# A change to a kernel

A Trainium2 kernel in Tile. Each change is traced through the code before it is run; then its result is given, and at the end why.

## The inputs

From the reference program:

~~~python
D_MODEL = 1024
BATCH = 1
SEQ = 4096
DEPTH = 1
A_DK = 128
A_DV = 128
A_HEADS = D_MODEL // (2 * A_DV)
CONV_K = 4
B_DK = 128
B_DV = 128
B_HEADS = D_MODEL // (2 * B_DV)
ROPE_BASE = 10000.0
CHUNK = 64
N_GROUPS = 8
EXPERTS_PER_GROUP = 8
N_EXPERTS = N_GROUPS * EXPERTS_PER_GROUP
TOP_K = 2
D_EXPERT = 256
EPS = 1e-6
A_QK = A_HEADS * A_DK
A_V = A_HEADS * A_DV
A_CONV = 2 * A_QK + A_V
B_QK = B_HEADS * B_DK
B_V = B_HEADS * B_DV
D_MIX = A_V + B_V
IN_SIZES = (A_QK, A_QK, A_V, A_V, A_HEADS, A_HEADS, B_QK, B_QK, B_V, B_V)
D_IN = sum(IN_SIZES)
kernel_name = "hybrid_deltanet_retention_hmoe"
_drawn_inputs = setup_inputs
def setup_inputs(seed: int = 0) -> dict:
    key = jax.random.key(seed)
    ks = jax.random.split(key, 20)
    f32 = jnp.float32
    def nrm(k, shape, scale):
        return jax.random.normal(k, shape, f32) * scale
    def gain(k, shape):
        return 1.0 + 0.02 * jax.random.normal(k, shape, f32)
    x = nrm(ks[0], (BATCH, SEQ, D_MODEL), 1.0)
    attn_norm = gain(ks[1], (DEPTH, D_MODEL))
    w_in = nrm(ks[2], (DEPTH, D_MODEL, D_IN), D_MODEL ** -0.5)
    conv_a = nrm(ks[3], (DEPTH, CONV_K, A_CONV), CONV_K ** -0.5)
    a_log = jnp.log(jax.random.uniform(ks[4], (DEPTH, A_HEADS), f32, 1.0, 16.0))
    dt = jnp.exp(jax.random.uniform(ks[5], (DEPTH, A_HEADS), f32, math.log(1e-3), math.log(1e-1)))
    dt_bias = dt + jnp.log(-jnp.expm1(-dt))
    norm_a = gain(ks[6], (DEPTH, A_DV))
    norm_b = gain(ks[7], (DEPTH, B_V))
    w_out = nrm(ks[8], (DEPTH, D_MIX, D_MODEL), D_MIX ** -0.5)
    ffn_norm = gain(ks[9], (DEPTH, D_MODEL))
    w_router_group = nrm(ks[10], (DEPTH, D_MODEL, N_GROUPS), D_MODEL ** -0.5)
    w_router_expert = nrm(ks[11], (DEPTH, D_MODEL, N_EXPERTS), D_MODEL ** -0.5)
    w_gate = nrm(ks[12], (DEPTH, N_EXPERTS, D_MODEL, D_EXPERT), D_MODEL ** -0.5)
    w_up = nrm(ks[13], (DEPTH, N_EXPERTS, D_MODEL, D_EXPERT), D_MODEL ** -0.5)
    w_down = nrm(ks[14], (DEPTH, N_EXPERTS, D_EXPERT, D_MODEL), D_EXPERT ** -0.5)
    final_norm = gain(ks[15], (D_MODEL,))
    return {"x": x, "attn_norm": attn_norm, "w_in": w_in, "conv_a": conv_a,
            "a_log": a_log, "dt_bias": dt_bias, "norm_a": norm_a, "norm_b": norm_b,
            "w_out": w_out, "ffn_norm": ffn_norm, "w_router_group": w_router_group,
            "w_router_expert": w_router_expert, "w_gate": w_gate, "w_up": w_up,
            "w_down": w_down, "final_norm": final_norm}
def setup_inputs(seed=0):
    import zlib
    import numpy as np
    out = dict(_drawn_inputs(seed))
    spreads = {}
    factors = {'norm_a': 14.963, 'norm_b': 15.061, 'final_norm': 8.196, 'ffn_norm': 5.98}
    for name, (base, spread) in spreads.items():
        noise = np.random.default_rng([zlib.crc32(name.encode()), seed]).standard_normal(out[name].shape)
        drawn = base * np.exp(spread * noise) if base else spread * noise
        out[name] = jnp.asarray(drawn.astype(out[name].dtype))
    for name, factor in factors.items():
        out[name] = (out[name] * factor).astype(out[name].dtype)
    return out
~~~

## The kernel

This version passes the check below. Parts that the changes do not touch are left out, as marked.

~~~python
import math
from contextlib import ExitStack
import numpy as np
import concourse.bass as bass
import concourse.tile as tile
from concourse import mybir
F32 = mybir.dt.float32
F32R = mybir.dt.float32r
BF = mybir.dt.bfloat16
I32 = mybir.dt.int32
AF = mybir.ActivationFunctionType
OP = mybir.AluOpType
PSUM = bass.MemoryType.PSUM
DRAM = bass.MemoryType.DRAM
P = 128
D = 1024
KC = D // P
T = 512
NT = T // P
EPS = 1e-6
HA = 4
DK = 128
GA, BA = 1536, 2048
QB, KB, VB, GB = 2056, 2568, 3080, 3592
NEXP, NGRP, EPG, DE = 64, 8, 8, 256
LEVELS = (1, 2, 4, 8, 16, 32, 64)
C_ID, C_UT, C_ONE, C_NEG = 0, 128, 256, 384
C_LV = 512
C_CV = C_LV + 128 * len(LEVELS)
C_EF = C_CV + 4
C_CB = C_EF + 4
C_N = C_CB + 512
def constants(S):
    i = np.arange(P)
    J, I = np.meshgrid(i, i, indexing="ij")
# ... lines 36 to 53 left out
    return c.astype(np.float32), rope
def rows(ap, off, pat):
    return bass.AP(tensor=ap.tensor, offset=ap.offset + off, ap=pat)
def mixer(tc, x, attn_norm, w_in, conv_a, a_log, dt_bias, norm_a, norm_b, cst, rope, mixed):
    nc = tc.nc
    S = x.shape[-2]
    DIN = w_in.shape[-1]
    with ExitStack() as ctx:
        cp = ctx.enter_context(tc.tile_pool(name="c", bufs=1))
        wp = ctx.enter_context(tc.tile_pool(name="w", bufs=2))
        xp = ctx.enter_context(tc.tile_pool(name="x", bufs=2))
        hp = ctx.enter_context(tc.tile_pool(name="h", bufs=1))
        gp = ctx.enter_context(tc.tile_pool(name="g", bufs=2))
        sp = ctx.enter_context(tc.tile_pool(name="s", bufs=2))
        pacc = ctx.enter_context(tc.tile_pool(name="pa", bufs=2, space=PSUM))
        ptr = ctx.enter_context(tc.tile_pool(name="pt", bufs=2, space=PSUM))
        psm = ctx.enter_context(tc.tile_pool(name="ps", bufs=4, space=PSUM))
        C = cp.tile([P, C_N], F32, name="cst")
# ... lines 72 to 76 left out
        prow = cp.tile([56, P], F32, name="prow")
        nc.sync.dma_start(prow[:48], rows(conv_a, 0, [[P, 48], [1, P]]))
        nc.sync.dma_start(prow[48:56], rows(attn_norm, 0, [[P, 8], [1, P]]))
        pcol = cp.tile([P, 56], F32, name="pcol")
        pp = ptr.tile([P, 512], F32, name="tr")
        nc.tensor.transpose(pp[:, :56], prow, ident[:56, :56])
        nc.vector.tensor_copy(pcol, pp[:, :56])
        nrow = cp.tile([P, 128 + 512 + 8], F32, name="nrow")
# ... lines 85 to 89 left out
        nega = cp.tile([P, 4], F32, name="nega")
# ... lines 91 to 93 left out
        ex = cp.tile([P, 16], F32, name="ex")
        nc.gpsimd.memset(ex[:, 0:8], -0.5)
        nc.gpsimd.memset(ex[:, 8:16], 0.5)
        halo = cp.tile([P, 12, 3], F32, name="halo")
        nc.gpsimd.memset(halo, 0.0)
        Sa = cp.tile([P, 4, P], F32, name="Sa")
        nc.gpsimd.memset(Sa, 0.0)
        Sb = cp.tile([P, 4, P], F32, name="Sb")
        nc.gpsimd.memset(Sb, 0.0)
        hh = hp.tile([P, KC, T], F32R, name="hh")
        hl = hp.tile([P, KC, T], F32R, name="hl")
        def load_w(c0, n):
            wh = wp.tile([P, KC, 264], F32R, name="wh")
            wl = wp.tile([P, KC, 264], F32R, name="wl")
            for k in range(KC):
                if k % 4 == 0:
                    raw = wp.tile([P, 4, 264], F32, name="wraw")
                    nc.sync.dma_start(raw[:, :, :n], rows(w_in, c0 + k * P * DIN, [[DIN, P], [P * DIN, 4], [1, n]]))
                sc = pcol[:, 48 + k:49 + k]
                nc.scalar.activation(wh[:, k, :n], raw[:, k % 4, :n], AF.Copy, scale=sc)
                nc.vector.scalar_tensor_tensor(wl[:, k, :n], raw[:, k % 4, :n], sc, wh[:, k, :n].bitcast(F32),
                                               op0=OP.mult, op1=OP.subtract)
            return wh, wl
        def proj_t(w, cc):
            wh, wl = w
            a = pacc.tile([P, T], F32, name="acc")
            for k in range(KC):
                s = slice(cc * P, cc * P + P)
                nc.tensor.matmul(a, wh[:, k, s], hh[:, k, :], start=(k == 0), stop=False)
                nc.tensor.matmul(a, wh[:, k, s], hl[:, k, :], start=False, stop=False)
                nc.tensor.matmul(a, wl[:, k, s], hh[:, k, :], start=False, stop=(k == KC - 1))
            return a
        def proj_n(w, tt, n):
            wh, wl = w
            a = pacc.tile([P, T], F32, name="acc")
            for k in range(KC):
                s = slice(tt * P, tt * P + P)
                nc.tensor.matmul(a[:, :n], hh[:, k, s], wh[:, k, :n], start=(k == 0), stop=False)
                nc.tensor.matmul(a[:, :n], hh[:, k, s], wl[:, k, :n], start=False, stop=False)
                nc.tensor.matmul(a[:, :n], hl[:, k, s], wh[:, k, :n], start=False, stop=(k == KC - 1))
            return a
        def silu_gate(a, nrm, n):
            th = gp.tile([P, 256], F32, name="th", bufs=1)
            nc.scalar.activation(th, a[:, :256], AF.Tanh, scale=0.5)
            gs = gp.tile([P, 256], F32, name="gs", bufs=8)
            nc.vector.scalar_tensor_tensor(gs, th, 1.0, a[:, :256], op0=OP.add, op1=OP.mult)
            nc.gpsimd.tensor_mul(gs.rearrange("p (a b) -> p a b", a=n), gs.rearrange("p (a b) -> p a b", a=n), nrm)
            return gs
        def norm_out(po, e, gs, t0, col):
            ss = sp.tile([P, 2], F32, name="ss", bufs=4)
            jk = sp.tile([P, P], BF, name="jk", bufs=2)
            for i in range(2):
                nc.scalar.activation(jk, po[:, i], AF.Square, accum_out=ss[:, i:i + 1])
            nc.vector.scalar_tensor_tensor(ss, ss, 1.0 / P, e, op0=OP.mult, op1=OP.add)
            nc.gpsimd.tensor_tensor(ss, ss, ex[:, 0:2], op=OP.pow)
            m = sp.tile([P, 2, P], F32, name="mx", bufs=3)
            for i in range(2):
                nc.vector.scalar_tensor_tensor(m[:, i], po[:, i], ss[:, i:i + 1], gs[:, i * P:i * P + P],
                                               op0=OP.mult, op1=OP.mult)
            nc.sync.dma_start(mixed[t0:t0 + P, col:col + 256], m.rearrange("p a b -> p (a b)"))
        for sb in range(S // T):
            t0 = sb * T
            st = sp.tile([P, 8], F32, name="st")
            for i in range(NT):
                xi = xp.tile([P, D], F32, name="xi", bufs=2)
                nc.sync.dma_start(xi, rows(x, (t0 + i * P) * D, [[D, P], [1, D]]))
                jx = gp.tile([P, D], BF, name="cv", bufs=1)
# ... lines 161 to 164 left out
                for q in range(2):
                    tr = ptr.tile([P, 4, P], F32, name="tr")
# ... lines 167 to 172 left out
            for pr in (1, 0):
# ... lines 174 to 176 left out
                if pr:
                    ba = gp.tile([P, NT, 8], F32, name="ba")
# ... lines 179 to 183 left out
                if pr:
                    co = gp.tile([P, 14, 16], F32, name="co")
                    v = lambda i: co[:, i]
                    v3 = lambda i: co[:, i].rearrange("p (a b) -> p a b", a=4)
                    BETA, GC, NEGC, EGC, DEC, ELAST = range(6)
                    TMP = 6
# ... lines 190 to 210 left out
                    pg = psm.tile([P, 512], F32, name="sm")
# ... lines 212 to 219 left out
                for wi, c0 in ((0, 0), (1, 512), (2, 1024)):
                    w = load_w(c0 + 256 * pr, 256)
                    if wi == 0:
                        qk = gp.tile([P, 2, 2, T], F32, name="qk")
                    elif wi == 2:
                        vt = gp.tile([P, 2, T], F32, name="vt", bufs=1)
                    for cc in range(2):
                        ch = wi * 4 + 2 * pr + cc
                        a = proj_t(w, cc)
                        xin = gp.tile([P, T + 3], F32, name="xin", bufs=2)
# ... lines 230 to 233 left out
                        cv = gp.tile([P, T], F32, name="cv", bufs=1)
# ... lines 235 to 242 left out
def gdn_pair(tc, sb, pr, co, gs, qkv, vt, L):
    nc = tc.nc
    sp, gp, ptr, psm, ex, Sa = L["sp"], L["gp"], L["ptr"], L["psm"], L["ex"], L["Sa"]
    ident, neg, C, norm_out = L["ident"], L["neg"], L["C"], L["norm_out"]
    BETA, GC, NEGC, EGC, DEC, ELAST = range(6)
# ... lines 248 to 250 left out
    tk = gp.tile([P, 6, 8], F32, name="tk")
    SSK, SSQ, RKI, BK, VS, EQ = range(6)
    kd = gp.tile([P, 2, NT, P], F32, name="kd", bufs=1)
    vr = gp.tile([P, 2, NT, P], F32, name="vr", bufs=1)
    jk = sp.tile([P, P], BF, name="jk", bufs=2)
    for i, h in enumerate(hs):
        tr = ptr.tile([P, NT, P], F32, name="tr")
# ... lines 258 to 262 left out
        tr = ptr.tile([P, NT, P], F32, name="tr")
# ... lines 264 to 276 left out
    at, qd, am = [], [], []
    for i, h in enumerate(hs):
        tr = ptr.tile([P, NT, P], F32, name="tr")
# ... lines 280 to 283 left out
        tr = ptr.tile([P, NT, P], F32, name="tr")
        for c in range(NT):
            nc.tensor.transpose(tr[:, c], col(GC, c, h).to_broadcast([P, P]), ident)
        E = gp.tile([P, NT, P], F32, name="E", bufs=1)
# ... lines 288 to 290 left out
        q = gp.tile([P, NT, P], F32, name="qd")
        nc.scalar.activation(q, tr, AF.Exp)
        nc.vector.tensor_tensor(q.rearrange("p a b -> p (a b)"), q.rearrange("p a b -> p (a b)"), qkv[:, i, 0], op=OP.mult)
        a_ = gp.tile([P, NT, P], F32, name="at")
        m_ = gp.tile([P, NT, P], F32, name="am")
        for c2 in range(2):
            g = psm.tile([P, 2, 256], F32, name="sm")
# ... lines 298 to 308 left out
    X, U = [None, None], [None, None]
    idb = ident[:, None, :].to_broadcast([P, NT, P])
    for li, m in enumerate(LEVELS):
        lv = C[:, C_LV + li * P:C_LV + li * P + P][:, None, :].to_broadcast([P, NT, P])
        mts = []
        for i in range(2):
            mt = gp.tile([P, NT, P], F32, name="mt", bufs=2)
            nc.gpsimd.tensor_tensor(mt, at[i], lv, op=OP.mult)
            mts.append(mt)
        for i in range(2):
            if m == 1:
                u = gp.tile([P, NT, P], F32, name="U")
                nc.vector.tensor_tensor(u, idb, mts[i], op=OP.subtract)
                tr = ptr.tile([P, NT, P], F32, name="tr")
                for c in range(NT):
                    nc.tensor.transpose(tr[:, c], u[:, c], ident)
                xx = gp.tile([P, NT, P], F32, name="X")
# ... lines 326 to 328 left out
            w = psm.tile([P, NT, P], F32, name="sm")
            for c in range(NT):
                nc.tensor.matmul(w[:, c], mts[i][:, c], X[i][:, c], start=True, stop=True)
            ws = gp.tile([P, NT, P], F32, name="ws")
            nc.scalar.activation(ws, w, AF.Copy)
            if m < 64:
                px = psm.tile([P, NT, P], F32, name="sm")
# ... lines 336 to 338 left out
            pu = psm.tile([P, NT, P], F32, name="sm")
# ... lines 340 to 342 left out
    for c in range(NT):
        cs = slice(c * P, c * P + P)
        pk = psm.tile([P, 2, P], F32, name="sm")
        for i, h in enumerate(hs):
            nc.tensor.matmul(pk[:, i], qkv[:, i, 1, cs], Sa[:, h], start=True, stop=True)
        r = sp.tile([P, 2, P], F32, name="r")
        for i, h in enumerate(hs):
            nc.vector.scalar_tensor_tensor(r[:, i], pk[:, i], col(NEGC, c, h), vr[:, i, c], op0=OP.mult, op1=OP.add)
        pz = psm.tile([P, 2, P], F32, name="sm")
        for i, h in enumerate(hs):
            nc.tensor.matmul(pz[:, i], U[i][:, c], r[:, i], start=True, stop=True)
        y = sp.tile([P, 2, P], F32, name="y")
        for i, h in enumerate(hs):
            nc.scalar.activation(y[:, i], pz[:, i], AF.Copy, scale=tkc(BK, i, c))
        po = psm.tile([P, 2, P], F32, name="sm")
# ... lines 358 to 360 left out
        pS = psm.tile([P, 2, P], F32, name="sm")
# ... lines 362 to 366 left out
def ret_pair(tc, sb, pr, L):
    nc = tc.nc
    sp, gp, ptr, psm, Sb = L["sp"], L["gp"], L["ptr"], L["psm"], L["Sb"]
# ... lines 370 to 373 left out
    rt = gp.tile([P, NT, 192], F32, name="rt")
    nc.sync.dma_start(rt, rows(rope, t0 * 192, [[192, P], [P * 192, NT], [1, 192]]))
    qk = []
    for c0 in (QB, KB):
        w = load_w(c0 + 256 * pr, 256)
        for i in range(NT):
            a = proj_n(w, i, 256)[:, :256].rearrange("p (h s d) -> p h s d", h=2, s=2)
            b = sp.tile([P, 2, 2, 64], F32, name="rb")
            cos = rt[:, i, 0:64]
            sin = rt[:, i, 64:192].rearrange("p (s d) -> p s d", s=2)
            o = gp.tile([P, 2, 2, 64], F32, name="rqk", bufs=9)
# ... lines 385 to 393 left out
    for i in range(NT):
        a = proj_n(w, i, 256)
        v = gp.tile([P, 2, P], F32, name="rv", bufs=5)
# ... lines 397 to 404 left out
    for c in range(NT):
        q, k = qk[c], qk[NT + c]
        tr = ptr.tile([P, 4, P], F32, name="tr")
# ... lines 408 to 410 left out
        qkt = gp.tile([P, 4, P], F32, name="qkt")
        nc.scalar.activation(qkt, tr, AF.Copy)
        pA = psm.tile([P, 2, P], F32, name="sm")
        for j in range(2):
            nc.tensor.matmul(pA[:, j], qkt[:, 2 + j], qkt[:, j], start=True, stop=True)
        am = gp.tile([P, 2, P], F32, name="ram")
        nc.vector.tensor_tensor(am, pA, utri[:, None, :].to_broadcast([P, 2, P]), op=OP.mult)
        po = psm.tile([P, 2, P], F32, name="sm")
# ... lines 419 to 421 left out
        pS = psm.tile([P, 2, P], F32, name="sm")
# ... lines 423 to 431 left out
NOV = 128
HALF = NEXP // 2
CAPS = [256, 232, 212, 196, 188, 180, 176, 168, 160, 156, 152, 148, 144, 140, 136, 134, 132, 130,
        128, 128, 124, 120, 118, 116, 112, 108, 104, 100, 96, 92, 84, 76]
ORDER = ([r for k in range(16) for r in (k, 16 + k)] + [r for k in range(16) for r in (16 + k, k)])
NTILE = [1 + (CAPS[r] > P) for r in ORDER]
def constants2():
    i = np.arange(P)
    J, I = np.meshgrid(i, i, indexing="ij")
# ... lines 441 to 457 left out
    def __init__(self, hi, lo):
        self.hi, self.lo = hi, lo
def mm3(nc, out, pairs):
    n = len(pairs)
    for i, (a, b) in enumerate(pairs):
        nc.tensor.matmul(out, a.hi, b.hi, start=(i == 0), stop=False)
        nc.tensor.matmul(out, a.hi, b.lo, start=False, stop=False)
        nc.tensor.matmul(out, a.lo, b.hi, start=False, stop=(i == n - 1))
def post(tc, x, mixed, w_out, ffn_norm, wrg, wre, cst2, x1, tab, perm, info, out):
    nc = tc.nc
    S = x.shape[-2]
    with ExitStack() as ctx:
        cp = ctx.enter_context(tc.tile_pool(name="c1", bufs=1))
        wp = ctx.enter_context(tc.tile_pool(name="w1", bufs=2))
        ap = ctx.enter_context(tc.tile_pool(name="a1", bufs=2))
        sp = ctx.enter_context(tc.tile_pool(name="s1", bufs=2))
        pacc = ctx.enter_context(tc.tile_pool(name="pa1", bufs=3, space=PSUM))
        ptr = ctx.enter_context(tc.tile_pool(name="pt1", bufs=3, space=PSUM))
        psm = ctx.enter_context(tc.tile_pool(name="ps1", bufs=2, space=PSUM))
        C = cp.tile([P, C2_N], F32, name="cst2")
        nc.sync.dma_start(C, cst2)
        ident = C[:, C2_ID:C2_ID + P]
        usb = cp.tile([P, P], BF, name="usb")
        nc.vector.tensor_copy(usb, C[:, C2_US:C2_US + P])
        oneb = cp.tile([P, P], BF, name="oneb")
        nc.vector.tensor_copy(oneb, C[:, C2_ONE:C2_ONE + P])
        ex = cp.tile([P, 8], F32, name="ex")
        nc.gpsimd.memset(ex, -0.5)
        zt = cp.tile([P, 512], F32, name="zt")
# ... lines 487 to 493 left out
        prow = cp.tile([8, P], F32, name="prow1")
        nc.sync.dma_start(prow, rows(ffn_norm, 0, [[P, 8], [1, P]]))
        pc = cp.tile([P, 8], F32, name="pcol1")
        pp = ptr.tile([P, 4, P], F32, name="tr")
        nc.tensor.transpose(pp[:, 0, :8], prow, ident[:8, :8])
        nc.vector.tensor_copy(pc, pp[:, 0, :8])
        wrr = cp.tile([P, KC, 72], F32, name="wrr")
        nc.sync.dma_start(wrr[:, :, 0:8], rows(wrg, 0, [[8, P], [P * 8, KC], [1, 8]]))
        nc.sync.dma_start(wrr[:, :, 8:72], rows(wre, 0, [[64, P], [P * 64, KC], [1, 64]]))
        wr = Split(cp.tile([P, KC, 72], F32R, name="wrh"), cp.tile([P, KC, 72], F32R, name="wrl"))
# ... lines 504 to 507 left out
        wo = Split(cp.tile([P, KC, D], F32R, name="woh"), cp.tile([P, KC, D], F32R, name="wol"))
        for k in range(KC):
            raw = wp.tile([P, D], F32, name="wraw1", bufs=3)
# ... lines 511 to 513 left out
        oacc = cp.tile([P, 64], BF, name="oacc")
        nc.gpsimd.memset(oacc, 0.0)
        oaf = cp.tile([P, 64], F32, name="oaf")
        nc.gpsimd.memset(oaf, 0.0)
        rev = C[:, C2_REV:C2_REV + 8]
        def split_t(src, hi, lo, sl):
            for q in range(2):
                tr = ptr.tile([P, 4, P], F32, name="tr")
                for j in range(4):
                    nc.tensor.transpose(tr[:, j], src[:, (4 * q + j) * P:(4 * q + j + 1) * P], ident)
                s = (slice(None), slice(4 * q, 4 * q + 4), sl)
                nc.scalar.activation(hi[s], tr, AF.Copy)
                nc.vector.tensor_tensor(lo[s], tr, hi[s].bitcast(F32), op=OP.subtract)
        scat = []
        for sb in range(S // T):
            t0 = sb * T
            rst = sp.tile([P, 8], F32, name="rst")
            xT = Split(ap.tile([P, KC, T], F32R, name="xh", bufs=1), ap.tile([P, KC, T], F32R, name="xl", bufs=1))
            for i in range(NT):
                m = ap.tile([P, D], F32, name="m")
                nc.sync.dma_start(m, mixed[t0 + i * P:t0 + (i + 1) * P, :])
                xi = ap.tile([P, D], F32, name="xi1")
                nc.sync.dma_start(xi, rows(x, (t0 + i * P) * D, [[D, P], [1, D]]))
                mT = Split(ap.tile([P, KC, P], F32R, name="mh"), ap.tile([P, KC, P], F32R, name="ml"))
                split_t(m, mT.hi, mT.lo, slice(0, P))
                for h in range(2):
                    a = pacc.tile([P, T], F32, name="acc")
# ... lines 541 to 545 left out
                jx = ap.tile([P, D], BF, name="jx", bufs=1)
# ... lines 547 to 550 left out
            lp = pacc.tile([P, T], F32, name="acc")
            mm3(nc, lp[:72], [(Split(wr.hi[:, k], wr.lo[:, k]), Split(xT.hi[:, k], xT.lo[:, k])) for k in range(KC)])
            lt = sp.tile([72, T], F32, name="lt")
            nc.vector.tensor_copy(lt, lp[:72])
            tr = ptr.tile([P, 4, P], F32, name="tr")
            for i in range(NT):
                nc.tensor.transpose(tr[:, i, :72], lt[:, i * P:i * P + P], ident[:72, :72])
            L = sp.tile([P, NT, 72], F32, name="L")
# ... lines 559 to 561 left out
            def t4(n=None):
                cnt[0] += 1
                return sp.tile([P, NT] if n is None else [P, NT, n], F32, name=f"r{cnt[0]}")
            b8 = lambda a: a[:, :, None].to_broadcast([P, NT, 8])
            revb = rev[:, None, :].to_broadcast([P, NT, 8])
            AX = mybir.AxisListType.X
            def first_max(v):
                mx, eq, kx, oh = t4(), t4(8), t4(), t4(8)
                nc.vector.tensor_reduce(mx, v, axis=AX, op=OP.max)
                nc.vector.tensor_tensor(eq, v, b8(mx), op=OP.is_equal)
                nc.vector.tensor_tensor(eq, eq, revb, op=OP.mult)
                nc.vector.tensor_reduce(kx, eq, axis=AX, op=OP.max)
                nc.vector.tensor_tensor(oh, eq, b8(kx), op=OP.is_equal)
                return mx, kx, oh
            def softmax_sum(v, mx):
                e, z = t4(8), t4()
                nc.vector.tensor_tensor(e, v, b8(mx), op=OP.subtract)
                nc.scalar.activation(e, e, AF.Exp)
                nc.vector.tensor_reduce(z, e, axis=AX, op=OP.add)
                nc.vector.reciprocal(z, z)
                return z
# ... lines 583 to 604 left out
            E = [t4(), t4()]
# ... lines 606 to 608 left out
            OH = []
            for oh in (oh1, oh2):
                o = sp.tile([P, NT, 8, 8], BF, name=f"OH{len(OH)}")
# ... lines 612 to 614 left out
            ob = sp.tile([P, NT, 64], BF, name="ob")
            nc.vector.tensor_tensor(ob, OH[0], OH[1], op=OP.add)
            pf = psm.tile([P, NT, 64], F32, name="pf")
# ... lines 618 to 627 left out
            osum = sp.tile([P, 64], F32, name="osum")
# ... lines 629 to 631 left out
            R = sp.tile([P, 2, NT, 8], F32, name="R")
# ... lines 633 to 638 left out
            di = sp.tile([P, 2, NT], I32, name="di")
# ... lines 640 to 653 left out
        cn = psm.tile([P, NT, 64], F32, name="pf")
        nc.tensor.matmul(cn[:, 0], oneb, oacc, start=True, stop=True)
        nc.tensor.matmul(cn[:64, 1, 0:2], oacc, oneb[:, 0:2], start=True, stop=True)
        cr = sp.tile([P, 64], F32, name="cr")
        nc.vector.tensor_copy(cr, cn[:, 0])
        q = sp.tile([64, 16], F32, name="q")
        cc = lambda i: q[:, i:i + 1]
        nc.vector.tensor_copy(cc(0), cn[:64, 1, 0:1])
        jk = sp.tile([64, 64], F32, name="jk1")
        gr = sp.tile([64, 4, 8], F32, name="gr")
        gi = sp.tile([64, 8], I32, name="gi")
        gt, gk, gh = gr[:, 0], gr[:, 1], gr[:, 2]
        nc.vector.tensor_reduce(gt, cr[:64].rearrange("p (g e) -> p g e", g=8), axis=mybir.AxisListType.X, op=OP.add)
        gq = sp.tile([64, 2, 8, 8], F32, name="gq")
# ... lines 668 to 672 left out
        nc.vector.tensor_tensor(gq[:, 0], gq[:, 0], gq[:, 1], op=OP.add)
        nc.vector.tensor_reduce(gk, gq[:, 0], axis=mybir.AxisListType.X, op=OP.add)
        nc.vector.tensor_scalar(gi, gk, 0.5, 0.25, op0=OP.mult, op1=OP.add)
        nc.vector.tensor_copy(gk, gi)
        nc.vector.tensor_scalar(gi, gk, 0.5, -0.25, op0=OP.mult, op1=OP.add)
        nc.vector.tensor_copy(gh, gi)
        nc.vector.scalar_tensor_tensor(gk, gh, -2.0, gk, op0=OP.mult, op1=OP.add)
        nc.vector.scalar_tensor_tensor(gt, gk, 1.0, C[:64, C2_G:C2_G + 8], op0=OP.mult, op1=OP.mult, accum_out=cc(12))
        nc.vector.scalar_tensor_tensor(jk, cr[:64], cc(0), C[:64, C2_LT:C2_LT + 64], op0=OP.is_equal, op1=OP.mult)
        nc.vector.scalar_tensor_tensor(jk, cr[:64], cc(0), jk, op0=OP.is_gt, op1=OP.add)
        nc.vector.scalar_tensor_tensor(jk.rearrange("p (g e) -> p g e", g=8), gk[:, :, None].to_broadcast([64, 8, 8]),
                                       cc(12), jk.rearrange("p (g e) -> p g e", g=8), op0=OP.is_equal, op1=OP.mult,
                                       accum_out=cc(3))
        nc.vector.tensor_scalar(cc(10), cc(3), HALF / 2 - 0.5, -float(NEXP), op0=OP.is_gt, op1=OP.mult)
        nc.vector.scalar_tensor_tensor(cc(10), cc(10), HALF + 1.0, cc(12), op0=OP.add, op1=OP.mult)
        nc.vector.scalar_tensor_tensor(cc(3), cc(3), 2.0, cc(10), op0=OP.mult, op1=OP.add)
        oh = sp.tile([64, 64], F32, name="oh")
        nc.vector.tensor_scalar(oh, C[:64, C2_I64:C2_I64 + 64], cc(3), None, op0=OP.is_equal)
        nc.vector.scalar_tensor_tensor(jk, oh, 1.0, C[:64, C2_CAP:C2_CAP + 64], op0=OP.mult, op1=OP.mult,
                                       accum_out=cc(4))
        nc.vector.scalar_tensor_tensor(cc(11), cc(4), 1.0 / 1024, cc(3), op0=OP.mult, op1=OP.add)
        pr = psm.tile([P, NT, 64], F32, name="pf")
        nc.tensor.matmul(pr[:, 0], C[:64, C2_P:C2_P + 1].to_broadcast([64, P]), oh, start=True, stop=True)
        nc.tensor.matmul(pr[:, 1], cc(11).to_broadcast([64, P]), ident[:64, :64], start=True, stop=True)
        pi = sp.tile([1, 64], I32, name="pi")
        nc.vector.tensor_copy(pi, pr[:1, 0])
        nc.sync.dma_start(perm, pi)
        rk = sp.tile([P, 64], F32, name="rk")
        nc.vector.tensor_copy(rk, pr[:, 1])
        nc.sync.dma_start(info[:, 0:64], rk)
        nc.vector.tensor_tensor(cc(5), cc(0), cc(4), op=OP.subtract)
        nc.vector.scalar_tensor_tensor(jk[:, :32], C[:64, C2_TH:C2_TH + 32], cc(5), C[:64, C2_ONE:C2_ONE + 32],
                                       op0=OP.is_lt, op1=OP.mult, accum_out=cc(6))
        pm = psm.tile([P, NT, 64], F32, name="pf")
        nc.tensor.matmul(pm[:64, 0, 0:2], C[:64, C2_US:C2_US + 64], cc(6).to_broadcast([64, 2]), start=True, stop=True)
        nc.tensor.matmul(pm[:, 0, 2:4], C[:64, C2_ONE:C2_ONE + P], cc(6).to_broadcast([64, 2]), start=True, stop=True)
        nc.vector.tensor_copy(cc(7), pm[:64, 0, 0:1])
        nc.vector.tensor_add(cc(8), cc(7), cc(6))
        io = sp.tile([64, 3, NOV], F32, name="io")
        nc.gpsimd.iota(io[:, 0], pattern=[[1, NOV]], base=0, channel_multiplier=0, allow_small_or_imprecise_dtypes=True)
        nc.vector.tensor_scalar(io[:, 1], io[:, 0], cc(7), None, op0=OP.is_ge)
        nc.vector.scalar_tensor_tensor(io[:, 1], io[:, 0], cc(8), io[:, 1], op0=OP.is_lt, op1=OP.mult)
# ... lines 715 to 718 left out
        po = psm.tile([P, NT, 64], F32, name="pf")
        pof = po.rearrange("p a b -> p (a b)")
        nc.tensor.matmul(pof[:, 0:NOV], C[:64, C2_P:C2_P + 1].to_broadcast([64, P]), io[:, 1], start=True, stop=True)
        nc.tensor.matmul(pof[:, NOV:2 * NOV], C[:64, C2_ONE:C2_ONE + P], io[:, 2], start=True, stop=True)
        ov = sp.tile([P, 2 * NOV + 1], F32, name="ov")
        nc.vector.tensor_copy(ov[:, :2 * NOV], pof)
        nc.vector.tensor_copy(ov[:, 2 * NOV:], pm[:, 0, 2:3])
        nc.sync.dma_start(info[:, 64:64 + 2 * NOV + 1], ov)
def moe(tc, ffn_norm, w_gate, w_up, w_down, final_norm, cst2, x1, tab, perm, info, out):
    nc = tc.nc
    S = out.shape[-2]
    TS = S + P
    orow = bass.AP(tensor=out.tensor, offset=out.offset, ap=[[D, S], [1, D]])
    BIG = 16384.0
    NX, NGU, NDN = 11, 6, 3
    with ExitStack() as ctx:
        cp = ctx.enter_context(tc.tile_pool(name="c2", bufs=1))
        wp = ctx.enter_context(tc.tile_pool(name="w2", bufs=2))
        ap = ctx.enter_context(tc.tile_pool(name="a2", bufs=2))
        sp = ctx.enter_context(tc.tile_pool(name="s2", bufs=2))
        pacc = ctx.enter_context(tc.tile_pool(name="pa2", bufs=2, space=PSUM))
        py = ctx.enter_context(tc.tile_pool(name="py2", bufs=2, space=PSUM))
        ptr = ctx.enter_context(tc.tile_pool(name="pt2", bufs=2, space=PSUM))
        pm = cp.tile([1, 64], I32, name="pm")
        nc.sync.dma_start(pm, perm)
        inf = cp.tile([P, 64 + 2 * NOV + 1], F32, name="inf")
        nc.sync.dma_start(inf, info)
        C = cp.tile([P, C2_N], F32, name="cst2m")
        nc.sync.dma_start(C, cst2)
        ident = C[:, C2_ID:C2_ID + P]
        i64 = C[:, C2_I64:C2_I64 + 64]
        prow = cp.tile([8, P], F32, name="prow2")
        nc.sync.dma_start(prow, rows(ffn_norm, 0, [[P, 8], [1, P]]))
        pc = cp.tile([P, 8], F32, name="pcol2")
        pp = ptr.tile([P, 4, P], F32, name="tr")
        nc.tensor.transpose(pp[:, 0, :8], prow, ident[:8, :8])
        nc.vector.tensor_copy(pc, pp[:, 0, :8])
        fn = cp.tile([P, D], F32, name="fn")
        nc.sync.dma_start(fn, rows(final_norm, 0, [[0, P], [1, D]]))
        nc.vector.tensor_scalar(fn, fn, -1.0, None, op0=OP.add)
        ex = cp.tile([P, 1], F32, name="ex2")
        nc.gpsimd.memset(ex, -0.5)
        rk = inf[:, 0:64]
        ovi = cp.tile([1, 2 * NOV + 1], I32, name="ovi")
        nc.vector.tensor_copy(ovi, inf[:1, 64:])
        xgs = [cp.tile([P, D], F32, name=f"xg{i}") for i in range(NX)]
        for t in xgs:
            nc.gpsimd.memset(t, 0.0)
        def expert(e):
            return nc.sync.value_load(e, min_val=0, max_val=NEXP - 1)
        class Weights:
            def __init__(self, e):
                self.e, self.reg, self.gu, self.raw, self.dn = e, None, [None, None], None, None
            def index(self):
                if self.reg is None:
                    self.reg = expert(self.e)
                return bass.ds(self.reg, 1)
            def fetch(self, j):
                if j < 2:
                    self.gu[j] = r = wp.tile([P, 4, T], F32, name="gu", bufs=NGU)
                    for s, w in ((0, w_gate), (1, w_up)):
                        src = w[0, self.index(), j * T:j * T + T, :].rearrange("a (k p) d -> p (a k) d", p=P)
                        nc.sync.dma_start(r[:, :, s * DE:s * DE + DE], src)
                else:
                    self.raw = wp.tile([P, 2, D], F32, name="dn", bufs=NDN)
                    nc.sync.dma_start(self.raw, w_down[0, self.index()].rearrange("a (k p) d -> p (a k) d", p=P))
            def split(self):
                self.dn = Split(wp.tile([P, 2, D], F32R, name="dh"), wp.tile([P, 2, D], F32R, name="dl"))
                for k in range(2):
                    nc.scalar.activation(self.dn.hi[:, k], self.raw[:, k], AF.Copy)
                    nc.vector.tensor_tensor(self.dn.lo[:, k], self.raw[:, k], self.dn.hi[:, k].bitcast(F32),
                                            op=OP.subtract)
        SEC, INV, RST, WT = 1, 2, 3, 4
        def meta(M, n, selfkey, loop):
            f = sp.tile([P, 6, 16], F32, name="mf")
            ix = sp.tile([P, 3, 16], I32, name="mi")
            v = lambda i: f[:, i, :n]
            w = lambda i: M[:, :n, i]
            lk = ap.tile([P, D], F32, name="g").rearrange("p (n e) -> p n e", e=64)[:, :n]
            nc.vector.tensor_tensor(lk, i64[:, None, :].to_broadcast([P, n, 64]),
                                    w(1)[:, :, None].to_broadcast([P, n, 64]), op=OP.is_equal)
            nc.vector.tensor_tensor(lk, lk, rk[:, None, :].to_broadcast([P, n, 64]), op=OP.mult)
            nc.vector.tensor_reduce(v(0), lk, axis=mybir.AxisListType.X, op=OP.add)
            nc.vector.tensor_copy(ix[:, 2, :n], v(0))
            nc.vector.tensor_copy(v(5), ix[:, 2, :n])
            nc.vector.tensor_tensor(v(0), v(0), v(5), op=OP.subtract)
            nc.vector.scalar_tensor_tensor(v(1), v(0), 1024.0, w(2), op0=OP.mult, op1=OP.is_le)
            if loop:
                nc.vector.tensor_scalar(v(2), w(1), 100.0, 1000.0, op0=OP.mult, op1=OP.add)
                nc.vector.tensor_mul(v(1), v(1), v(2))
            else:
                nc.vector.tensor_scalar(v(1), v(1), 1000.0, None, op0=OP.mult)
            nc.vector.tensor_add(v(0), v(5), v(1))
            sec = v(SEC)
            nc.vector.tensor_tensor(sec, v(0), selfkey, op=OP.is_lt)
            nc.vector.tensor_mul(sec, sec, w(5))
            for j, m in ((0, w(5)), (1, sec)):
                nc.vector.scalar_tensor_tensor(v(5), m, -BIG, w(0), op0=OP.mult, op1=OP.add)
                nc.vector.tensor_scalar(ix[:, j, :n], v(5), BIG, None, op0=OP.add)
            nc.vector.scalar_tensor_tensor(v(RST), w(4), 1.0, w(5), op0=OP.add, op1=OP.subtract)
            nc.vector.reciprocal(v(5), v(RST))
            nc.vector.tensor_tensor(v(INV), v(5), sec, op=OP.mult)
            nc.vector.tensor_tensor(v(INV), v(5), v(INV), op=OP.subtract)
            nc.vector.scalar_tensor_tensor(v(WT), v(RST), -1.0, sec, op0=OP.add, op1=OP.mult)
            nc.vector.tensor_tensor(v(WT), v(RST), v(WT), op=OP.subtract)
            nc.vector.scalar_tensor_tensor(v(WT), w(3), 0.5, v(WT), op0=OP.mult, op1=OP.mult)
            return f, ix
        done, gathers = [], []
        def free_of(ins, others, why):
            for o in others:
                tc.declare_no_dep(ins, o, reason=why)
        class Rows:
            def __init__(self, place, fx, n, xg, R):
                self.place, (self.f, self.ix), self.n, self.xg, self.R = place, fx, n, xg, R
                self.G = -(-R // 16) * 16
            def col(self, i):
                return self.f[:, i, self.n:self.n + 1]
            def idx(self, i):
                return bass.IndirectOffsetOnAxis(ap=self.ix[:self.G, i, self.n:self.n + 1], axis=0)
            def gather(self):
                nc.gpsimd.indirect_dma_start(out=self.xg[:self.G], out_offset=None, in_=x1, in_offset=self.idx(0),
                                             bounds_check=S - 1, oob_is_err=False)
            def scale(self):
                nc.scalar.activation(self.xg, self.xg, AF.Copy, scale=self.col(RST))
            def turn(self, xT, o):
                R = self.R
                for q in range(2):
                    tr = ptr.tile([P, 4, P], F32, name="tr")
                    for j in range(4):
                        nc.tensor.transpose(tr[:, j, :R], self.xg[:R, (4 * q + j) * P:(4 * q + j + 1) * P],
                                            ident[:R, :R])
                    nc.vector.tensor_tensor(xT[:, 4 * q:4 * q + 4, o:o + R], tr[:, :, :R],
                                            pc[:, 4 * q:4 * q + 4, None].to_broadcast([P, 4, R]), op=OP.mult)
            def down(self, w, h, o):
                R, self.y = self.R, []
                for c in range(2):
                    y = py.tile([P, T], F32, name="y")
                    s = slice(c * T, c * T + T)
                    mm3(nc, y[:R], [(Split(h.hi[:, k, o:o + R], h.lo[:, k, o:o + R]),
                                     Split(w.hi[:, k, s], w.lo[:, k, s])) for k in range(2)])
                    self.y.append(y)
            def gather_y(self):
                gy = nc.gpsimd.indirect_dma_start(out=self.xg[:self.G], out_offset=None, in_=orow,
                                                  in_offset=self.idx(1), bounds_check=S - 1, oob_is_err=False)
                gathers.append(gy.ins)
                free_of(gy.ins, [so for e, so in done if e >= self.place - 1],
                        "neighbours in the order share no token")
            def add(self):
                R = self.R
                for c in range(2):
                    s = slice(c * T, c * T + T)
                    nc.vector.scalar_tensor_tensor(self.xg[:R, s], self.y[c][:R], self.f[:R, WT, self.n:self.n + 1],
                                                   self.xg[:R, s], op0=OP.mult, op1=OP.add)
            def square(self):
                self.ss = sp.tile([P, 2], F32, name="ss2", bufs=4)
                self.g = ap.tile([P, D], F32, name="g")
                nc.scalar.activation(self.g, self.xg, AF.Square, accum_out=self.ss[:, 0:1])
            def rms(self):
                ss = self.ss
                nc.vector.tensor_scalar(ss[:, 0:1], ss[:, 0:1], 1.0 / D, EPS, op0=OP.mult, op1=OP.add)
                nc.gpsimd.tensor_tensor(ss[:, 1:2], ss[:, 0:1], ex, op=OP.pow)
            def gain(self):
                nc.scalar.activation(self.g, fn, AF.Copy, scale=self.col(SEC), bias=1.0)
            def norm(self):
                ss = self.ss
                nc.vector.tensor_scalar(ss[:, 1:2], ss[:, 1:2], self.col(SEC), self.col(INV), op0=OP.mult, op1=OP.add)
                nc.vector.scalar_tensor_tensor(self.xg, self.xg, ss[:, 1:2], self.g, op0=OP.mult, op1=OP.mult)
            def scatter(self):
                so = nc.gpsimd.indirect_dma_start(out=orow, out_offset=self.idx(0), in_=self.xg[:self.G],
                                                  in_offset=None, bounds_check=S - 1, oob_is_err=False)
                free_of(so.ins, gathers + [i for _, i in done], "rows of other tokens, or gathered before")
                done.append((self.place, so.ins))
        class Expert:
            def __init__(self, w, tiles):
                self.w, self.tiles = w, tiles
                self.R = sum(t.R for t in tiles)
            def each(self, f):
                for t in self.tiles:
                    getattr(t, f)()
            def turn(self, i):
                if i == 0:
                    self.xT = ap.tile([P, KC, 2 * P], F32, name="xT")
                if i < len(self.tiles):
                    self.tiles[i].turn(self.xT, i * P)
            def up(self, i):
                R = self.R
                o = pacc.tile([P, 2, 2 * P], F32, name="gu"[i])
                for b in range(2):
                    for k in range(KC):
                        nc.tensor.matmul(o[:, b, :R], self.w.gu[k // 4][:, k % 4, i * DE + b * P:i * DE + b * P + P],
                                         self.xT[:, k, :R], start=(k == 0), stop=(k == KC - 1))
                if i == 0:
                    self.g = o
                else:
                    self.u = o
            def silu(self):
                R = self.R
                g, u = self.g[:, :, :R], self.u[:, :, :R]
                h = ap.tile([P, 2, 2 * P], F32, name="h", bufs=1)[:, :, :R]
                hi, lo = (ap.tile([P, 2, 2 * P], F32R, name=n)[:, :, :R] for n in ("hh", "hl"))
                nc.scalar.activation(h, g, AF.Tanh, scale=0.5)
                nc.vector.scalar_tensor_tensor(h, h, 1.0, g, op0=OP.add, op1=OP.mult)
                nc.vector.tensor_tensor(h, h, u, op=OP.mult)
                nc.scalar.activation(hi, h, AF.Copy)
                nc.vector.tensor_tensor(lo, h, hi.bitcast(F32), op=OP.subtract)
                self.h = Split(hi, lo)
            def down(self):
                for i, t in enumerate(self.tiles):
                    t.down(self.w.dn, self.h, i * P)
        G = 8
        tabe = tab.rearrange("(e s) w -> e s w", e=NEXP)
        first = np.cumsum([0] + NTILE)
        def table(i0):
            M = sp.tile([P, 16, 8], F32, name="M")
            for i in range(i0, i0 + G):
                n, k = int(first[i] - first[i0]), NTILE[i]
                src = tabe[bass.ds(expert(pm[0:1, i:i + 1]), 1), 0:k * P, :].rearrange("e (s p) w -> p (e s) w", p=P)
                nc.sync.dma_start(M[:, n:n + k], src)
            n = int(first[i0 + G] - first[i0])
            key = C[:, C2_KEY + int(first[i0]):C2_KEY + int(first[i0]) + n]
            return lambda: meta(M, n, key, False)
        with tc.manual_schedule():
            W = [Weights(pm[0:1, e:e + 1]) for e in range(NEXP)]
            gq = [(e, j) for e in range(NEXP) for j in range(2)]
            dq = list(range(NEXP))
            def fetch_gu(e):
                while gq and 2 * gq[0][0] + gq[0][1] <= 2 * e + NGU + 1:
                    n, j = gq.pop(0)
                    W[n].fetch(j)
            def fetch_dn(e):
                while dq and dq[0] <= e + NDN:
                    W[dq.pop(0)].fetch(2)
            X, tb, pend = [], {}, {}
            def new(e):
                if e < NEXP:
                    ts = []
                    for i in range(NTILE[e]):
                        t = int(first[e]) + i
                        ts.append(Rows(e, tb[e // G], t - int(first[e - e % G]), xgs[t % NX],
                                       min(P, CAPS[ORDER[e]] - i * P)))
                    X.append(Expert(W[e], ts))
                    X[e].each("gather")
            tb[0] = table(0)()
# ... lines 962 to 969 left out
            for e in range(NEXP + 2):
                c, n, m, p, q = (X[i] if 0 <= i < len(X) else None for i in (e, e + 1, e + 2, e - 1, e - 2))
                if e % G == 3 and e + 5 < NEXP:
                    pend[(e + 5) // G] = table(e + 5)
# ... lines 974 to 998 left out
                if e % G == 4 and (e + 4) // G in pend:
                    tb[(e + 4) // G] = pend[(e + 4) // G]()
# ... lines 1001 to 1005 left out
        K = nc.values_load(ovi[0:1, 2 * NOV:2 * NOV + 1], min_val=0, max_val=NOV)
        with tc.For_i(0, K, 1) as j:
# ... lines 1008 to 1010 left out
            M = sp.tile([P, 16, 8], F32, name="M")
            nc.sync.dma_start(M[:, 0], tab[bass.ds(w.reg * TS + o, P), :])
            sk = sp.tile([P, 2], F32, name="sk")
            nc.sync.dma_start(sk[:, 0:1], info[:, bass.ds(j + 64, 1)])
            nc.vector.tensor_scalar(sk[:, 1:2], sk[:, 0:1], 100.0, 1000.0, op0=OP.mult, op1=OP.add)
            fx = meta(M, 1, sk[:, 1:2], True)
            done.clear()
# ... lines 1018 to 1020 left out
            w.split()
            x = Expert(w, [Rows(NEXP + 2, fx, 0, xgs[0], P)])
            for f in ("gather", "scale"):
                x.each(f)
# ... lines 1025 to 1031 left out
def body(tc, x, attn_norm, w_in, conv_a, a_log, dt_bias, norm_a, norm_b, w_out, ffn_norm, wrg, wre,
         w_gate, w_up, w_down, final_norm, cst, rope, cst2, out, parts=7, mixed_in=None):
    S = x.shape[-2]
    with tc.tile_pool(name="dr", bufs=1, space=DRAM) as dp:
        mixed = mixed_in if mixed_in is not None else dp.tile([S, D], F32, name="mixed")
        x1 = dp.tile([S, D], F32, name="x1")
        tab = dp.tile([NEXP * (S + P), 8], F32, name="tab")
        perm = dp.tile([1, 64], I32, name="perm")
        info = dp.tile([P, 64 + 2 * NOV + 1], F32, name="info")
# ... lines 1041 to 1046 left out
_INS = ["x", "attn_norm", "w_in", "conv_a", "a_log", "dt_bias", "norm_a", "norm_b", "w_out", "ffn_norm",
        "w_router_group", "w_router_expert", "w_gate", "w_up", "w_down", "final_norm"]
def kernel(**inputs):
    import concourse.bacc as bacc
    from concourse.bass_utils import run_bass_kernel_spmd
    arrays = {n: np.ascontiguousarray(inputs[n]) for n in _INS}
    S = arrays["x"].shape[1]
    arrays["cst"], arrays["rope"] = constants(S)
    arrays["cst2"] = constants2()
    arrays = {f"in_{n}_dram": a for n, a in arrays.items()}
    nc = bacc.Bacc("TRN2", target_bir_lowering=False, num_devices=1)
    args = [nc.dram_tensor(n, a.shape, mybir.dt.from_np(a.dtype), kind="ExternalInput").ap()
            for n, a in arrays.items()]
    out = nc.dram_tensor("out_0_dram", (1, S, D), F32, kind="ExternalOutput").ap()
    with tile.TileContext(nc) as tc:
        body(tc, *args, out)
    r = run_bass_kernel_spmd(nc, [arrays], core_ids=[0])
    return r.results[0]["out_0_dram"]
~~~

## The check

Each version is built for the chip and then run in the instruction-level simulator with its race detector on. The run must end, and the outputs must be finite and agree with the reference within bounds. A version can fail by a data race, a semaphore race, a deadlock, NaN or inf, wrong values, a read of memory that it has not written, or a refusal by the build. The simulator fills memory that was never written with NaN and refuses most reads of bytes that still belong to an earlier tile. Tile gives a tile its slot at its first write; tiles of one tag take their slots in the order in which the code first writes them, while other ready work may be reordered; a deadlock over slots is found when the kernel is built.

## Change 1, to the kernel above

~~~diff
--- before.py
+++ after.py
@@ -790,15 +790,16 @@
                                             op=OP.subtract)
         SEC, INV, RST, WT = 1, 2, 3, 4
         def meta(M, n, selfkey, loop):
-            f = sp.tile([P, 6, 16], F32, name="mf")
-            ix = sp.tile([P, 3, 16], I32, name="mi")
+            f = sp.tile([P, 6, 16], F32, name="mf", bufs=3)
+            ix = sp.tile([P, 3, 16], I32, name="mi", bufs=3)
             v = lambda i: f[:, i, :n]
             w = lambda i: M[:, :n, i]
-            lk = ap.tile([P, D], F32, name="g").rearrange("p (n e) -> p n e", e=64)[:, :n]
-            nc.vector.tensor_tensor(lk, i64[:, None, :].to_broadcast([P, n, 64]),
-                                    w(1)[:, :, None].to_broadcast([P, n, 64]), op=OP.is_equal)
-            nc.vector.tensor_tensor(lk, lk, rk[:, None, :].to_broadcast([P, n, 64]), op=OP.mult)
-            nc.vector.tensor_reduce(v(0), lk, axis=mybir.AxisListType.X, op=OP.add)
+            for i in range(n):
+                j = sp.tile([P, 64], F32, name="lk")
+                nc.vector.scalar_tensor_tensor(j, i64, M[:, i, 1:2], rk, op0=OP.is_equal, op1=OP.mult,
+                                               accum_out=f[:, 0, i:i + 1])
+                if i % 4 == 3:
+                    yield
             nc.vector.tensor_copy(ix[:, 2, :n], v(0))
             nc.vector.tensor_copy(v(5), ix[:, 2, :n])
             nc.vector.tensor_tensor(v(0), v(0), v(5), op=OP.subtract)
@@ -809,12 +810,14 @@
             else:
                 nc.vector.tensor_scalar(v(1), v(1), 1000.0, None, op0=OP.mult)
             nc.vector.tensor_add(v(0), v(5), v(1))
+            yield
             sec = v(SEC)
             nc.vector.tensor_tensor(sec, v(0), selfkey, op=OP.is_lt)
             nc.vector.tensor_mul(sec, sec, w(5))
             for j, m in ((0, w(5)), (1, sec)):
                 nc.vector.scalar_tensor_tensor(v(5), m, -BIG, w(0), op0=OP.mult, op1=OP.add)
                 nc.vector.tensor_scalar(ix[:, j, :n], v(5), BIG, None, op0=OP.add)
+            yield
             nc.vector.scalar_tensor_tensor(v(RST), w(4), 1.0, w(5), op0=OP.add, op1=OP.subtract)
             nc.vector.reciprocal(v(5), v(RST))
             nc.vector.tensor_tensor(v(INV), v(5), sec, op=OP.mult)
@@ -823,6 +826,12 @@
             nc.vector.tensor_tensor(v(WT), v(RST), v(WT), op=OP.subtract)
             nc.vector.scalar_tensor_tensor(v(WT), w(3), 0.5, v(WT), op0=OP.mult, op1=OP.mult)
             return f, ix
+        def finish(steps):
+            while True:
+                try:
+                    next(steps)
+                except StopIteration as end:
+                    return end.value
         done, gathers = [], []
         def free_of(ins, others, why):
             for o in others:
@@ -936,7 +945,7 @@
                 nc.sync.dma_start(M[:, n:n + k], src)
             n = int(first[i0 + G] - first[i0])
             key = C[:, C2_KEY + int(first[i0]):C2_KEY + int(first[i0]) + n]
-            return lambda: meta(M, n, key, False)
+            return meta(M, n, key, False)
         with tc.manual_schedule():
             W = [Weights(pm[0:1, e:e + 1]) for e in range(NEXP)]
             gq = [(e, j) for e in range(NEXP) for j in range(2)]
@@ -948,7 +957,7 @@
             def fetch_dn(e):
                 while dq and dq[0] <= e + NDN:
                     W[dq.pop(0)].fetch(2)
-            X, tb, pend = [], {}, {}
+            X, tb = [], {}
             def new(e):
                 if e < NEXP:
                     ts = []
@@ -958,7 +967,7 @@
                                        min(P, CAPS[ORDER[e]] - i * P)))
                     X.append(Expert(W[e], ts))
                     X[e].each("gather")
-            tb[0] = table(0)()
+            tb[0] = finish(table(0))
             fetch_gu(-1)
             fetch_dn(-1)
             for e in (0, 1, 2):
@@ -969,8 +978,8 @@
             X[0].turn(1)
             for e in range(NEXP + 2):
                 c, n, m, p, q = (X[i] if 0 <= i < len(X) else None for i in (e, e + 1, e + 2, e - 1, e - 2))
-                if e % G == 3 and e + 5 < NEXP:
-                    pend[(e + 5) // G] = table(e + 5)
+                if e % G == 0 and e + G < NEXP:
+                    pend = table(e + G)
                 new(e + 3)
                 if n:
                     n.turn(0)
@@ -996,8 +1005,11 @@
                     fetch_gu(e)
                     c.w.split()
                     fetch_dn(e)
-                if e % G == 4 and (e + 4) // G in pend:
-                    tb[(e + 4) // G] = pend[(e + 4) // G]()
+                if e - e % G + G < NEXP:
+                    if e % G < 4:
+                        next(pend)
+                    elif e % G == 4:
+                        tb[e // G + 1] = finish(pend)
                 if m:
                     m.each("scale")
                 if p:
@@ -1013,7 +1025,7 @@
             sk = sp.tile([P, 2], F32, name="sk")
             nc.sync.dma_start(sk[:, 0:1], info[:, bass.ds(j + 64, 1)])
             nc.vector.tensor_scalar(sk[:, 1:2], sk[:, 0:1], 100.0, 1000.0, op0=OP.mult, op1=OP.add)
-            fx = meta(M, 1, sk[:, 1:2], True)
+            fx = finish(meta(M, 1, sk[:, 1:2], True))
             done.clear()
             gathers.clear()
             for i in range(3):
~~~

### Trace

1. The diff, hunk by hunk.
 - `meta` head: tags `mf` and `mi` go from the pool's 2 slots to 3. The `lk` view of tag `g` and its three vector instructions go. In their place, n `scalar_tensor_tensor` calls write a new tag `lk` ([P,64], 2 slots), with `accum_out=f[:, 0, i:i + 1]` and a yield after i = 3, 7, 11.
 - `meta` middle: two bare yields.
 - `finish`: drives a generator to its return value.
 - `table`: returns the generator unstarted, not a lambda.
 - `pend` becomes one variable, and `tb[0] = finish(table(0))`.
 - Expert loop: `table(e + G)` moves to e%G == 0; `next(pend)` runs at e%G = 0..3 and `finish(pend)` at 4.
 - `For_i`: `finish(meta(...))`.

2. Sizes of n. In `CAPS`, the entries above 128 are ranks 0 to 17 (256 down to 130), 18 in all. `ORDER` pairs k with 16+k. For k = 0 and 1 both have two tiles; for other k the first has two and the second one. Eight experts cover four values of k, so n is 4+4+3+3 = 14 for groups 0 and 4, and 12 for the rest. Every n fits the 16 columns of `f`, `ix` and `M`.

3. Can `next(pend)` run off the end of the generator? For n = 12 the yields come after i = 3, 7, 11, then the two bare ones: 5 in all. For n = 14 the same three indices match, and tiles 12 and 13 are done on the way to the first bare yield. The four `next` calls at e%G = 0..3 use yields 1 to 4. `finish` at 4 meets the fifth, then the `StopIteration` carrying `(f, ix)`. With n = 1 in the loop there are only two yields, both swallowed by `finish`. No bare `next` sees the end.

4. Is `pend` always the right generator? Creation needs e%G == 0 and e+8 < 64: e = 0, 8, ..., 48. Use needs e - e%G + 8 < 64, that is e ≤ 55. At e = 56..63 the left side is 64, at 64 and 65 it is 72, so nothing is touched. Trip e = 0 creates group 1 and steps it in the same trip; e = 27 steps group 4; e = 52 finishes group 7 into `tb[7]`. Creation and use cover the same groups.

5. Is `tb[g]` ready when read? `new(e + 3)` first asks for group 1 at e = 5 (expert 8). `tb[e // G + 1]` is assigned at e = 4, after all vector writes have been issued, and the gather's read of `ix` is an ordinary tile dependency. The last first-use is expert 56 at e = 53, against e = 52. One trip of margin remains.

6. Slots of `mf`. Group 0 takes the first, group 1 at e = 0 the second, group 2 at e = 8 the third. Group 0's experts 0..7 still have work as `q` up to e = 9, so with a two-slot tag group 2's first write at e = 8 would have found both slots held. With `bufs=3`, group 3 takes group 0's slot at e = 16, after trip 9. Group 7 at e = 48 takes the slot of group 4, whose experts 32..39 end at e = 41. `mi` is first written later still (e%G = 3), so it is looser. The loop's tile after the experts takes group 5's slot, idle by then. The raised count closes the slot-deadlock suspicion.

7. Slots of `M` (2). Group 2's load at e = 8 replaces group 0's, whose reads ended before the expert loop. Group 3's at e = 16 replaces group 1's, last read in `finish` at e = 4. The loop's `M` reuses a finished one.

8. The first read of `M` now follows its DMA within one trip. Could the vector queue wait on a sync queue that itself waits on the vector queue? The M loads are issued at the head of trip e. Ahead of them on sync are fetches up to `fetch_gu(e-1)` and `fetch_dn(e-1)`. The limit 2e+7 with six `gu` slots asks for the slot of index 2e+1, expert e's matmuls, when called in trip e; hence trip e-1 for those already queued. These depend on work issued before the metadata steps. The wait is latency only, as far as the printed lines show; lines 974 to 998 are left out.

9. The new instruction. `M[:, i, 1:2]` is a [P,1] fp32 pointer scalar; `i64` and `rk` are [P,64] fp32 in SBUF from partition 0, so no quadrants differ. The form (is_equal, then mult, with an accumulator) stands in `post` for `cc(3)`, where the result serves as a count, so the accumulator sums. One of 64 products is nonzero at most, giving the same value as the removed reduce: rank plus cap/1024, or 0 for no match. Each column 0..n-1 of `f[:, 0]` is written before `tensor_copy(ix[:, 2, :n], v(0))` reads it.

10. Ordering of that read. The Trainium skill's VectorE page warns that the drain does not make a same-engine read after write safe. Here the accumulator outputs and `v(0)` are declared operands of one Tile tile, so the dependency tracking emits the wait. The two `lk` slots are scratch never read. Reuse of the name `j` by the later `for j, m` does no harm, and `v`'s `i` is a parameter.

11. Yielded gaps. Between steps other vector work runs, but all intermediate values live in `f` and `ix` of the pending group, held under their own slots. `v(5)` is rewritten only inside one step or by the same generator. No flop state is carried across a yield.

12. Removed block. `lk` held a `g` slot; now only `square` allocates `g`, so pressure on that tag falls. Growth elsewhere is 384+192+512 bytes per partition before padding, against printed large tiles of about 193 KB and the roughly 208 KiB that the Trainium skill's SBUF page gives as usable. `C2_N` is defined in a part left out, so an exact total cannot be formed, but the growth is small.

13. `declare_no_dep` lists are untouched: `place`, `done` and `gathers` keep their meaning, and the loop still clears them after `meta`.

14. Weighing: no fault was found. The riskiest new access is the first write of group 2's `f` at e = 8 while group 0's is still read through trip 9; `name="mf", bufs=3` closes it. The forecast is a pass, with residual doubt over the unseen lines of the expert loop.

Verdict before the run: it passes the check (chance of passing: 90 in 100).

### Result

The version passed the check.

## Why change 1 passed

A near version deadlocked:

~~~text
DeadlockException: Deadlock detected!
Tile mf_33531 (needed by I-33534, InstTensorScalarPtr from kernel.py::799) is waiting for a slot of tag 'mf' (without tag= or offset=, a tile's tag is its name) of pool 's2' (bufs=2); all of that tag's slots are held by mf_31963, mf_32279.
Tile tr_33620 (needed by I-33621, InstMatmult from kernel.py::857) is waiting for a slot of tag 'tr' (without tag= or offset=, a tile's tag is its name) of pool 'pt2' (bufs=2); all of that tag's slots are held by tr_33566, tr_33572.
[cut]
~~~

From that version to this one:

~~~diff
--- before.py
+++ after.py
@@ -791,6 +791,6 @@
         SEC, INV, RST, WT = 1, 2, 3, 4
         def meta(M, n, selfkey, loop):
-            f = sp.tile([P, 6, 16], F32, name="mf")
-            ix = sp.tile([P, 3, 16], I32, name="mi")
+            f = sp.tile([P, 6, 16], F32, name="mf", bufs=3)
+            ix = sp.tile([P, 3, 16], I32, name="mi", bufs=3)
             v = lambda i: f[:, i, :n]
             w = lambda i: M[:, :n, i]
~~~

The riskiest place is how long a group's `mf` tile lives. `pend = table(e + G)` is now made at `e % G == 0` and stepped in the same trip, so group 2 first writes `f` at e = 8. Group 0's `f` is then still needed: expert 7 is the `q` expert of trip 9, and its scale, weight and norm columns come from that tile. Group 1's tile is live too, so three are in use, and `name="mf", bufs=3` holds them. Group 3, at e = 16, takes group 0's slot after its last use.

The near version differs only in `bufs`. Its message has the first `mf` write, an `InstTensorScalarPtr`, waiting with both slots held by `mf_31963` and `mf_32279`, likely groups 0 and 1. The readers that would free group 0 are issued after that write under `tc.manual_schedule()`, so the wait cannot end; the `tr` wait is likely a consequence.

The kernel before the change needed two slots only, because it first wrote `mf` at `e % G == 4`: e = 12 for group 2, after trip 9.

The rule, from the message and the code: a tag needs as many slots as tiles live at once.

On a chip. No chip run of this version is shown, and a pass in the simulator leaves that open.

The trace in hindsight. Step 6 decided it: it placed group 2's first write at e = 8 and group 0's last use at e = 9, the fault of the near version.

Step 2 has one false phrase: "for other k the first has two and the second one". In the second half `ORDER` lists `(16 + k, k)`, so there the first has one and the second two. The sums 14 and 12 stand.

Step 6's remark that `mi` is looser holds: its first write comes at e = 11, so two `mi` slots look enough (not run).

Step 8 leaned on left-out lines for queue order, and step 12 on the unprinted `C2_N`; the build and run settle both for this version.

To carry over. When a computation is spread over earlier loop trips, recount for each of its tags the tiles alive at the new first write, including those read by the trailing pipeline stages, against `bufs`.
